# A change to a kernel

A Trainium2 kernel in raw Bass. Each change is traced through the code before it is run; then its result is given, and at the end why.

## The inputs

From the reference program:

~~~python
D_MODEL = 1024
BATCH = 1
SEQ = 1024
DEPTH = 2
DEC_BATCH = 8
DEC_SEQ = 8
PAST_LEN = 8192
PAGE_SIZE = 128
GLA_HEADS = 4
GLA_DK = 32
GLA_DV = 64
GLA_WIDTH = GLA_HEADS * GLA_DV
GLA_LOWRANK = 16
GLA_GATE_TAU = 16.0
GLA_CHUNK = 32
LRU_WIDTH = 256
LRU_BLOCKS = 4
LRU_BLOCK_W = LRU_WIDTH // LRU_BLOCKS
CONV_WIDTH = 4
LRU_C = 8.0
MLA_HEADS = 8
MLA_NOPE = 64
MLA_ROPE = 32
MLA_V = 64
MLA_WIDTH = MLA_HEADS * MLA_V
MLA_Q_LORA = 256
MLA_KV_LORA = 128
ROPE_THETA = 10000.0
ATTN_Q_BLOCK = 128
MIX_WIDTH = GLA_WIDTH + LRU_WIDTH + MLA_WIDTH
D_FF = -(-8 * D_MODEL // (3 * 256)) * 256
DEEPNORM_ALPHA = (2.0 * DEPTH) ** 0.25
DEEPNORM_BETA = (8.0 * DEPTH) ** -0.25
IN_SIZES = (GLA_HEADS * GLA_DK, GLA_HEADS * GLA_DK, GLA_WIDTH, GLA_WIDTH, GLA_LOWRANK,
            LRU_WIDTH, LRU_WIDTH, MLA_Q_LORA, MLA_KV_LORA, MLA_ROPE)
IN_COLS = sum(IN_SIZES)
kernel_name = 'hybrid_gla_rglru_mla_deepnorm_adaln_step'
~~~

The reference program's inputs, by name, type and shape:

~~~text
x_prompt: float32 [1, 1024, 1024]
x_sample: float32 [8, 8, 1024]
c_prompt: float32 [1, 1024]
c_sample: float32 [8, 1024]
state_gla: float32 [2, 8, 4, 32, 64]
state_lru: float32 [2, 8, 256]
state_conv: float32 [2, 8, 3, 256]
cache_ckv: float32 [2, 640, 128, 128]
cache_krope: float32 [2, 640, 128, 32]
page_table: int32 [8, 64]
ln_in_g: float32 [1024]
ln_in_b: float32 [1024]
w_ada: float32 [2, 1024, 6144]
b_ada: float32 [2, 6144]
w_in: float32 [2, 1024, 1712]
gla_w_gate: float32 [2, 16, 128]
gla_b_gate: float32 [2, 128]
gla_norm_g: float32 [2, 64]
lru_conv_w: float32 [2, 4, 256]
lru_conv_b: float32 [2, 256]
lru_w_a: float32 [2, 4, 64, 64]
lru_b_a: float32 [2, 256]
lru_w_x: float32 [2, 4, 64, 64]
lru_b_x: float32 [2, 256]
lru_lambda: float32 [2, 256]
mla_q_norm_g: float32 [2, 256]
mla_w_uq: float32 [2, 256, 8, 96]
mla_kv_norm_g: float32 [2, 128]
mla_w_uk: float32 [2, 128, 8, 64]
mla_w_uv: float32 [2, 128, 8, 64]
w_out: float32 [2, 1024, 1024]
ln1_g: float32 [2, 1024]
ln1_b: float32 [2, 1024]
ffn_w_gu: float32 [2, 1024, 5632]
ffn_w_down: float32 [2, 2816, 1024]
ln2_g: float32 [2, 1024]
ln2_b: float32 [2, 1024]
~~~

## The kernel

This version passes the check below. Parts that the changes do not touch are left out, as marked.

~~~python
from contextlib import ExitStack
import numpy as np
import concourse.bass as bass
from concourse import mybir
F32 = mybir.dt.float32
BF16 = mybir.dt.bfloat16
F32R = mybir.dt.float32r
I32 = mybir.dt.int32
ALU = mybir.AluOpType
ACT = mybir.ActivationFunctionType
AX = mybir.AxisListType
P = 128
D = 1024
KD = D // P
DEPTH = 2
# ... lines 16 to 19 left out
T = TP + TS
NBLK = 9
# ... lines 22 to 35 left out
ALPHA = (2.0 * DEPTH) ** 0.25
# ... lines 37 to 45 left out
Q_ADA, Q_LN1G, Q_LN1B, Q_LN2G, Q_LN2B = 0, 48, 56, 64, 72
Q_CW, Q_CB, Q_BA, Q_BX, Q_LAM, Q_N = 80, 88, 90, 92, 94, 96
M_SH1, M_SC1, M_G1, M_SH2, M_SC2, M_G2 = 0, 8, 16, 24, 32, 40
C_ID, C_GP, C_LP, C_MP, C_GS, C_LS, C_MS, C_BD = 0, 128, 388, 516, 644, 780, 844, 908
C_CM, C_ONE, C_SM, C_RT, C_RC, C_CS, C_RM, C_SEL, C_II, C_N = 1164, 1292, 1420, 1932, 2220, 3308, 3820, 3828, 3837, 3901
# ... lines 51 to 92 left out
def build(nc, a, out, n_phys):
    ctx = ExitStack()
    with ctx:
        base0 = -(-nc.sbuf_base // 64) * 64
        def at(name, off, shape, dt=F32):
            return nc.alloc_sbuf_tensor_at(name, shape, dt, offset=base0 + off)[:]
        o_xt, o_ht, o_c = 0, KD * T * 4, 2 * KD * T * 4
# ... lines 100 to 102 left out
        CST = at("consts", o_c, [P, C_N])
# ... lines 104 to 108 left out
        ADA = at("adaT", o, [P, 48, 9]); o += up(48 * 36)
        PRM = at("params", o, [P, Q_N]); o += up(Q_N * 4)
# ... lines 111 to 138 left out
        def bank(i, n=1):
            return PSUM[:, i:i + n, :].rearrange("p b x -> p (b x)")
# ... lines 141 to 144 left out
        def sem(name):
            s = held[-1].enter_context(nc.semaphore(name))
            taken.append(s.num)
            return s
# ... lines 149 to 172 left out
        def bc(ap, n):
            return ap.unsqueeze(len(ap.shape)).to_broadcast(list(ap.shape) + [n])
# ... lines 175 to 186 left out
        def row_norm(name, y_row, g_row, b_row, added, yc):
# ... lines 188 to 210 left out
            def finish(dve, lk, blk):
# ... lines 212 to 218 left out
                dve.scalar_tensor_tensor(y_row(blk)[0:n], y_row(blk)[0:n], RS[0:n, blk % 2, :], halves(b_row[0:n]),
                                         ALU.mult, ALU.add).then_inc(yc, 1)
# ... lines 221 to 223 left out
        def group_norm(name, zr, g_col, b_col, sh, sc, added, rows_at, back_psum):
# ... lines 225 to 289 left out
            def keep(eng, par, g, c):
# ... lines 291 to 294 left out
                affine(eng, XT[:, c, t0:t0 + w], back_psum(g, c)[:, 0:w], PRM[:, g_col + c:g_col + c + 1],
                       PRM[:, b_col + c:b_col + c + 1]).then_inc(xt[par], 1)
            def modulate(eng, par, g, t0, t1, one=None):
                eng.wait_ge(tb, KD * (g + 1))
                eng.wait_ge(xt[par], 4 * g + 4)
                for k in range(par, KD, 2) if one is None else (par + 2 * one,):
                    affine(eng, HT[:, k, t0:t1], XT[:, k, t0:t1], ADA[:, sc + k, 0:1],
                           ADA[:, sh + k, 0:1]).then_inc(md[par], 1)
            def params(dve):
                dve.tensor_scalar(PRM[:, g_col:g_col + 16], PRM[:, g_col:g_col + 16], ALPHA, None, ALU.mult).then_inc(xd, 1)
                dve.wait_ge(xd, 1)
            def samples(dve):
# ... lines 307 to 310 left out
                dve.tensor_tensor(hs, xs, bc(ADA[:, sc:sc + KD, 1:9], ST), ALU.mult).then_inc(pm, 1)
                dve.wait_ge(pm, 1)
                dve.tensor_tensor(hs, hs, bc(ADA[:, sh:sh + KD, 1:9], ST), ALU.add).then_inc(md[1], 1)
# ... lines 314 to 329 left out
        def modulate_samples(eng, done, sh, sc):
            for c in range(KD):
                hs = HT[:, c, TP:T].rearrange("p (b t) -> p b t", b=SB)
                xs = XT[:, c, TP:T].rearrange("p (b t) -> p b t", b=SB)
                eng.tensor_tensor(hs, xs, bc(ADA[:, sc + c, 1:9], ST), ALU.mult).then_inc(done, 1)
            eng.wait_ge(done, KD)
            for c in range(KD):
                hs = HT[:, c, TP:T].rearrange("p (b t) -> p b t", b=SB)
                eng.tensor_tensor(hs, hs, bc(ADA[:, sh + c, 1:9], ST), ALU.add).then_inc(done, 1)
# ... lines 339 to 355 left out
        def ada_vectors(eng, done, ps, m_0, m_1):
            eng.tensor_tensor(ADA[:, m_0:m_1], ps[:, m_0 * 9:m_1 * 9].rearrange("p (m n) -> p m n", n=9),
                              bc(PRM[:, Q_ADA + m_0:Q_ADA + m_1], 9), ALU.add).then_inc(done, 1)
# ... lines 359 to 364 left out
        def of(name, at=None):
            v = a[name] if name in a else out[name]
            names = "abcdefg"[:len(v.shape) - 1]
            return v[bass.ds(layer[0] if at is None else at, 1)].rearrange(f"o {' '.join(names)} -> (o {names[0]}) {' '.join(names[1:])}")
        layer = [None]
# ... lines 370 to 374 left out
        def ada_quarter(pe, acc, src, k):
            j = k % 4
            return pe.matmul(acc[32 * j:32 * j + 9], CTT[:, k, :], src, start=(k < 4), stop=(k >= 4))
# ... lines 378 to 380 left out
        AEV = at("ada_rows", (end - 1024) // 32 * 32, [P, 256])
        ADA_PAIRS, ADA_BLK = 24, 3
        def ada_row(m):
            return None if m < M_G1 else DEPTH - 1 - layer[0]
        def ada_load(eng, pairs, s_aw, s_aa, done=0):
            for q, p in list(enumerate(pairs))[done:]:
                if q >= NWA:
                    eng.wait_ge(s_aa, q - NWA + 1)
                eng.dma_start(WAN[q % NWA], of("w_ada", ada_row(2 * p))[2 * p:2 * p + 2].rearrange(
                    "m p k n -> p m k n")).then_inc(s_aw[q % NWA], 16)
        def ada_turn(pe, p):
            for m in (2 * p, 2 * p + 1):
                ins = pe.matmul(bank(7)[:, m * 9:m * 9 + 9], AEV[:, (m % 2) * P:(m % 2) * P + P],
                                CST[:, C_SEL:C_SEL + 9], start=True, stop=True)
            return ins
        def ada_pair(pe, pairs, q, s_aw, s_ac, s_aa):
            if q:
                pe.wait_ge(s_ac, q)
                ada_turn(pe, pairs[q - 1])
            pe.wait_ge(s_aw[q % NWA], 16 * (q // NWA + 1))
            for k in range(KD):
                ins = ada_quarter(pe, bank(6)[:, 0:256].rearrange("p (m n) -> p m n", m=2), WAN[q % NWA][:, :, k, :], k)
            ins.then_inc(s_aa, 1)
        def ada_keep(act, q, s_aa, s_ac):
            act.wait_ge(s_aa, q + 1)
            act.copy(AEV, bank(6)[:, 0:256]).then_inc(s_ac, 1)
# ... lines 407 to 418 left out
        assert o_b <= o_tokb - KD * CB * 4 and o_b1 + (KD - KB0) * CB * 4 <= end and o_b1 + KD * P * 4 <= end
        o_raw = (o_b1, o_in, o_in + KD * P * 4)
        o_thi = (o_small, o_in + 2 * KD * P * 4, o_in + 3 * KD * P * 4)
        WTR = [at(f"w_in_T_{i}", o, [P, KD, P]) for i, o in enumerate(o_raw)]
        WTL = [at(f"w_in_T_lo_{i}", o, [P, KD, P]) for i, o in enumerate(o_raw)]
        WTH = [at(f"w_in_T_hi_{i}", o, [P, KD, P]) for i, o in enumerate(o_thi)]
        KRN = at("kr_turned", o_small + KD * P * 4, [P, NBLK, ROPE])
        assert o_small + KD * P * 4 + NBLK * ROPE * 4 <= r1
        o = o_tokb - NBLK * CA * 4 - 2 * T * 4
        assert o >= o_bh
# ... lines 429 to 433 left out
        assert o <= o_tokb - NBLK * CA * 4
        o = o_xt
        XC = at("lru_xc", o, [P, 2, T]); o += up(2 * T * 4)
        o_lr = o
        LR = at("lru_r", o, [P, 2, T]); o += up(2 * T * 4)
        o_li = o
        LI = [at(f"lru_i_{c}", o + c * T * 4, [P, T]) for c in range(2)]
        LV = [at(f"lru_inv_{c}", o + c * T * 4, [P, T]) for c in range(2)]
# ... lines 442 to 448 stand in the diff
        CVO = at("conv_new", o, [P, 2, 9, 3]); o += up(2 * 27 * 4 + 8)
        H0 = at("lru_h0", o, [P, 2, SB]); o += up(2 * SB * 4)
        HN = at("lru_hn", o, [P, 2, 9]); o += up(72 + 24)
        SPL = at("softplus", o, [P, 2, 2]); o += up(32)
        SP8 = at("softplus8", o, [P, 2]); o += up(32)
# ... lines 454 to 459 stand in the diff
        def stage_in():
            s_mm = sem("in_group_done")
# ... lines 462 to 480 stand in the diff
                return at_item[("T", j, 2)] + 1
            s_wb = [sem(f"w_in_B_{k}_in") for k in range(KD)]
            s_wa, s_wt, s_p = sem("w_in_A_in"), [sem(f"w_in_T_{i}_in") for i in range(3)], sem("params_in")
            s_hh, s_hl, s_bh, s_bl, s_ah, s_al, s_th, s_tl = (sem(x) for x in (
                "in_h_rounded", "in_h_rest", "w_B_rounded", "w_B_rest", "w_A_rounded", "w_A_rest", "w_T_rounded", "w_T_rest"))
# ... lines 486 to 491 stand in the diff
            def wbh(k):
# ... lines 493 to 496 left out
            gx = GX.rearrange("p b x -> p (b x)")
            def was_read(eng, g):
                eng.wait_ge(s_ev[reader(g)], rank[g])
            with nc.Block() as block:
                @block.sync
                def _(sp):
                    for k in range(KD):
                        sp.dma_start(WBR[:, k], of("w_in_B")[:, k]).then_inc(s_wb[k], 16)
                    sp.dma_start(WAR, of("w_in_A")).then_inc(s_wa, 16)
                    sp.dma_start(PRM[:, 0:Q_ADA + M_G1], of("params")[:, 0:Q_ADA + M_G1]).then_inc(s_p, 16)
                    sp.dma_start(PRM[:, Q_ADA + M_G1:Q_ADA + 48],
                                 of("params", ada_row(M_G1))[:, Q_ADA + M_G1:Q_ADA + 48]).then_inc(s_p, 16)
                    sp.dma_start(PRM[:, Q_ADA + 48:Q_N], of("params")[:, Q_ADA + 48:Q_N]).then_inc(s_p, 16)
                    sp.dma_start(XKEPT, XT.rearrange("p k t -> p (k t)")).then_inc(s_xs, 16)
                    sp.wait_ge(s_xs, 16)
                    sp.dma_start(WG[0:LOWRANK], of("gla_w_gate")).then_inc(s_wg, 16)
                    sp.dma_start(WG[LOWRANK:LOWRANK + 1], of("gla_b_gate")).then_inc(s_wg, 16)
                    sp.dma_start(CVS, of("conv_state")).then_inc(s_li, 16)
                    sp.dma_start(WLRU, of("w_lru")).then_inc(s_li, 16)
                    sp.dma_start(H0, of("lru_state")).then_inc(s_li, 16)
# ... lines 517 to 522 stand in the diff
                            sp.wait_ge(s_mm, A_END)
                        else:
                            sp.wait_ge(s_mm, t_end(j - 3))
                        sp.dma_start(WTR[j % 3], of("w_in_T")[:, :, i * P:i * P + P]).then_inc(s_wt[j % 3], 16)
                        if j == 0:
                            sp.dma_start(GK, of("mla_kv_norm_g").partition_broadcast(P)).then_inc(s_mg, 16)
                            sp.dma_start(GQ, of("mla_q_norm_g").partition_broadcast(P)).then_inc(s_mg, 16)
                    sp.wait_ge(s_cv, 1)
                    sp.dma_start(of("conv_out"), CVO).then_inc(s_out, 16)
                    sp.wait_ge(s_hn, 1)
                    sp.dma_start(of("lru_out"), HN).then_inc(s_out, 16)
                    sp.wait_ge(s_out, 32)
                    sp.wait_ge(s_p, 48)
                @block.tensor
                def _(pe):
                    def part(g, k):
                        kind, i, n = items[g]
# ... lines 540 to 545 left out
                        wh, wl, w = (WAH[:, k, :], WAL[:, k, :], CA) if kind == "A" else (wbh(k), WBL[:, k, :], CB)
                        return three_passes(pe, bank(g % 8)[0:r, 0:w], HIN[:, k, t0:t0 + r], HIL[:, k, t0:t0 + r],
                                            wh, wl, first, last)
                    def glr_turned(g, x):
                        b0, b1 = GCHUNKS[x]
                        if x == 0:
                            was_read(pe, NBLK - 1)
                            was_read(pe, NBLK - 2)
                        for b in range(b0, b1):
                            n = rows(b)
                            ins = pe.transpose(bank(g % 8)[0:LOWRANK, (b - b0) * P:(b - b0) * P + n], TOKB[0:n, b, 0:LOWRANK],
                                               CST[0:n, C_ID:C_ID + n])
                        return ins
                    def glr_gate(g, x):
                        b0, b1 = GCHUNKS[x]
                        pe.wait_ge(s_wg, 32)
                        was_read(pe, at_item[("G", x, 0)])
                        for b in range(b0, b1):
                            n = rows(b)
# ... lines 565 to 570 stand in the diff
                        pe.wait_ge(s_xc, c + 1)
                        return pe.matmul(bank(g % 8)[:, 0:n], WLRU[:, w, c, :], XC[:, c, t0:t0 + n], start=True, stop=True)
                    for k in range(KD):
                        pe.wait_ge(s_hl, k + 1)
                        pe.wait_ge(s_bl, k + 1)
                        for g in range(8):
                            ins = part(g, k)
                            if k == KD - 1:
                                ins.then_inc(s_mm, 1)
                    for g in range(8, len(items)):
                        kind, i, n = items[g]
                        was_read(pe, g - 8)
                        if kind == "G":
                            ins = glr_turned(g, i)
                        elif kind == "W":
# ... lines 586 to 591 stand in the diff
                            for k in range(KD):
                                if kind == "A" and i == 0:
                                    pe.wait_ge(s_al, k + 1)
                                ins = part(g, k)
                        ins.then_inc(s_mm, 1)
                def read(eng, par, g):
                    def put(o, i, scale=None):
                        if scale is not None and par == 0:
                            return eng.mul(o, i, scale)
                        if scale is not None:
                            return eng.tensor_scalar(o, i, scale, None, ALU.mult)
                        return eng.copy(o, i) if par == 0 else eng.tensor_copy(o, i)
                    kind, i, n = items[g]
                    eng.wait_ge(s_mm, g + 1)
                    ps = bank(g % 8)
                    if kind == "A":
                        ins = put(TOKA[0:rows(i), i, :], ps[0:rows(i), 0:CA])
                    elif kind == "B":
                        ins = put(TOKB[0:rows(i), i, :], ps[0:rows(i), 0:CB])
                    else:
                        t0, w = GROUPS[n]
                        wp = min(t0 + w, TP) - t0
                        i = TSEQ[i]
                        if i == 0:
                            ins = put(GQT[:, t0:t0 + w], ps[:, 0:w], DK ** -0.5)
                        elif i == 1:
                            ins = put(GKT[:, t0:t0 + w], ps[:, 0:w])
                        else:
                            ins = put(LXP[:, i - 2, 3 + t0:3 + t0 + wp], ps[:, 0:wp])
                            if wp < w:
                                ins = put(LXS[:, i - 2, :, 3:3 + ST],
                                          ps[:, wp:w].rearrange("p (b t) -> p b t", b=SB))
                    ins.then_inc(s_ev[par], 1)
                @block.scalar
                def _(act):
# ... lines 627 to 630 left out
                    def latent_squares():
                        act.wait_ge(s_mz, 1)
                        was_read(act, NBLK - 1)
                        was_read(act, NBLK - 2)
# ... lines 635 to 642 left out
                    def glr_kept(g, x):
# ... lines 644 to 646 left out
                        act.wait_ge(s_mm, g + 1)
                        act.copy(GLT[0:LOWRANK, b0 * P:b0 * P + w], bank(g % 8)[0:LOWRANK, 0:w]).then_inc(s_ev[0], 1)
                    def log_gates():
                        act.wait_ge(s_p, 48)
                        lk(act.activation(SPL[:, 0, :], PRM[:, Q_LAM:Q_LAM + 2], ACT.Abs))
                        lk(act.activation(SPL[:, 0, :], SPL[:, 0, :], ACT.Exp, scale=-1.0))
                        for x, (b0, b1) in enumerate(GCHUNKS):
                            n, w = gate_rows(x)
                            g = at_item[("W", x, 0)]
                            act.wait_ge(s_mm, g + 1)
                            ins = act.activation(gx[0:n, b0 * P:b0 * P + w], bank(g % 8)[0:n, 0:w], ACT.Abs)
                        lk(ins)
                        for x, (b0, b1) in enumerate(GCHUNKS):
# ... lines 660 to 663 left out
                        for x, (b0, b1) in enumerate(GCHUNKS):
                            n, w = gate_rows(x)
                            v = gx[0:n, b0 * P:b0 * P + w]
                            act.activation(v, v, ACT.Ln, bias=1.0).then_inc(s_a, 1)
# ... lines 668 to 675 stand in the diff
                        dst, b = ((LR[:, c], Q_BA), (LI[c], Q_BX))[w]
                        if c == 0 and k == 0:
                            was_read(act, at_item[("W", 2, 0)])
                        act.wait_ge(s_mm, g + 1)
                        act.activation(dst[:, t0:t0 + n], bank(g % 8)[:, 0:n], ACT.Sigmoid,
                                       bias=PRM[:, b + c:b + c + 1]).then_inc(s_ev[0], 1)
# ... lines 682 to 695 left out
                            act.activation(LV[c], LV[c], ACT.Exp, scale=-1.0).then_inc(s_lv, 1)
                    def root():
# ... lines 698 to 703 stand in the diff
                        act.wait_ge(s_mm, g + 1)
                        act.activation(LG[:, TSEQ[i] - 4, t0:t0 + w], bank(g % 8)[:, 0:w],
                                       ACT.Gelu_apprx_tanh).then_inc(s_ev[0], 1)
# ... lines 707 to 713 left out
                    for g, (kind, i, n) in enumerate(items):
                        if (kind, i) == ("A", 6):
# ... lines 716 to 718 left out
                        if reader(g) == 0:
                            if kind == "G":
# ... lines 721 to 726 stand in the diff
                                read(act, 0, g)
                        if (kind, i) == ("A", 2):
                            latent_squares()
                        if (kind, i) == ("A", 5):
# ... lines 731 to 738 left out
                def _(dve):
# ... lines 740 to 743 left out
                    def kr_rope():
                        v = CST[:, C_RT:C_RT + NBLK * 32].rearrange("p (b x) -> p b x", b=NBLK)
# ... lines 746 to 749 left out
                        was_read(dve, NBLK - 1)
                        was_read(dve, NBLK - 2)
# ... lines 752 to 756 left out
                        dve.tensor_tensor(k2, k2, KRS[:, 1], ALU.add)
# ... lines 758 to 768 left out
                    def gate_kept(g, x):
                        b0, b1 = GCHUNKS[x]
                        n, w = gate_rows(x)
                        gb = GB.rearrange("p b x -> p (b x)")
# ... lines 773 to 778 stand in the diff
                        lk(dve.tensor_tensor(SP8, SP8, SPL[:, 1, :], ALU.add))
                        lk(dve.tensor_scalar(SP8, SP8, LRU_C, None, ALU.mult))
                    def conv(c):
                        g = at_item[("T", c, 2)]
                        was_read(dve, g)
                        was_read(dve, g - 1)
                        dve.wait_ge(s_st, 1)
                        for sample in (False, True):
                            y, ys = XC[:, c, 0:TP], XC[:, c, TP:T].rearrange("p (b t) -> p b t", b=SB)
                            for kk in range(4):
                                w = PRM[:, Q_CW + 4 * c + kk:Q_CW + 4 * c + kk + 1]
                                x, xs = LXP[:, c, kk:kk + TP], LXS[:, c, :, kk:kk + ST]
                                o_, i_ = (ys, xs) if sample else (y, x)
                                if kk == 0:
                                    lk(dve.tensor_scalar(o_, i_, w, PRM[:, Q_CB + c:Q_CB + c + 1], ALU.mult, ALU.add))
                                else:
                                    ins = dve.scalar_tensor_tensor(o_, i_, w, o_, ALU.mult, ALU.add)
# ... lines 796 to 798 left out
                    def decay(c):
                        was_read(dve, at_item[("L", c, 2)])
# ... lines 801 to 805 left out
                    def scan(c):
# ... lines 807 to 813 left out
                        lk(dve.tensor_tensor(us, us, H0[:, c, :], ALU.add))
                        lk(dve.memset(as_, 0.0))
                        dve.tensor_tensor_scan(XC[:, c], an, u, 0.0, ALU.mult, ALU.add).then_inc(s_h, 1)
# ... lines 817 to 831 left out
                    for g, (kind, i, n) in enumerate(items):
                        if (kind, i) == ("A", 6):
                            split(0)
# ... lines 835 to 841 stand in the diff
                            latent_norms()
                        if (kind, i, n) == ("T", 0, 2):
                            softplus()
                            conv(0)
# ... lines 846 to 851 stand in the diff
                        if (kind, i, n) == ("T", 3, 2):
                            factors()
# ... lines 854 to 856 left out
                def _(pool):
# ... lines 858 to 863 left out
                    pool.wait_ge(s_mm, A_END)
# ... lines 865 to 875 left out
                    for j in range(2):
                        was_read(pool, at_item[("T", j, 2)])
                        was_read(pool, at_item[("T", j, 1)])
# ... lines 879 to 884 left out
                    for c in range(2):
                        was_read(pool, at_item[("L", c, 5)])
# ... lines 887 to 898 left out
        SSC = at("gla_sample_states", o, [P, SB, DV]); o += up(SB * DV * 4)
        Q2M = at("gla_q_by_seq", o, [P, SB, TS]); o += up(SB * TS * 4)
# ... lines 901 to 907 stand in the diff
            s_si, s_out, s_z, s_mx = sem("gla_states_in"), sem("gla_stored"), sem("gla_zeroed"), sem("lru_mixed")
            s_cum, s_cl, s_e, s_f, s_at_, s_am, s_o, s_u, s_uh, s_s, s_bd = (sem(x) for x in (
# ... lines 910 to 912 left out
                "gla_o_copied", "sample_factors", "gla_rms_sum", "gla_rms_root", "gla_gated", "gla_turned",
                "gla_turn_read_act", "gla_turn_read_dve"))
# ... lines 915 to 921 stand in the diff
            assert sum(PER_STEP) == len(pairs)
            def pairs_of(s):
# ... lines 924 to 928 left out
            with nc.Block() as block:
                @block.sync
                def _(sp):
                    ada_load(sp, pairs[:2], s_aw, s_aa)
                    sp.dma_start(SSC, of("gla_state")).then_inc(s_si, 16)
                    ada_load(sp, pairs, s_aw, s_aa, 2)
                    sp.wait_ge(s_s, SMP)
                    sp.dma_start(of("gla_prompt"), SR[:, 4 * SMP % 12]).then_inc(s_out, 16)
                    sp.wait_ge(s_s, NBLK)
                    sp.dma_start(of("gla_sample"), SSC).then_inc(s_out, 16)
# ... lines 939 to 950 left out
                def _(pe):
                    def cumulate(blk):
# ... lines 953 to 957 left out
                        pe.matmul(ps[:, 0:2 * n], GB[0:n, blk, :], CST[0:n, cg:cg + 2 * n], start=True, stop=True)
                        pe.matmul(ps[0:n, 2 * P:3 * P], CST[0:n, cl:cl + n], GB[0:n, blk, :], start=True, stop=True)
# ... lines 960 to 1035 left out
                    pe.wait_ge(s_ac, len(pairs))
                    ada_turn(pe, pairs[-1]).then_inc(s_at, 1)
# ... lines 1038 to 1115 left out
                def _(dve):
                    lk = chain(dve, "gla_dve")
                    dve.memset(bank(6)[:, 0:256], 0.0).then_inc(s_az, 1)
                    def first(blk):
# ... lines 1120 to 1130 left out
                        if blk == SMP:
# ... lines 1132 to 1134 left out
                            dve.tensor_tensor(K2M, K2[0:TS, blk % 2, :].unsqueeze(1).to_broadcast([TS, SB, P]),
                                              bc(CST[0:TS, C_RM:C_RM + SB], P), ALU.mult).then_inc(s_k2, 1)
# ... lines 1137 to 1153 left out
                    def states(blk):
                        dve.wait_ge(s_u, blk + 1)
                        x, ch = EX[:, blk % 2, 2], length(blk)
                        if blk == SMP:
# ... lines 1158 to 1160 left out
                            dve.tensor_tensor(SSC, SSC, bank(4).rearrange("p (b v) -> p b v", b=SB),
                                              ALU.add).then_inc(s_s, 1)
# ... lines 1163 to 1175 left out
                    def squares(i):
# ... lines 1177 to 1182 left out
                        dve.tensor_reduce(GS[:, H_GLA * b0:H_GLA * b1], x.rearrange("p b (h v) -> p (b h) v", h=H_GLA),
                                          AX.X, ALU.add).then_inc(s_n, 1)
# ... lines 1185 to 1222 left out
        HP = H // 2
# ... lines 1224 to 1243 left out
        def stage_mla_prompt():
# ... lines 1245 to 1260 left out
            QORD = (7, 0, 6, 1, 5, 2, 4, 3)
            def probs(i):
                return (PRS if i // 2 % 2 else PRL)[:, i % 2]
            items = [(hp, qb, f) for hp in range(HP) for qb in QORD for f in range(2)]
# ... lines 1265 to 1288 left out
            with nc.Block() as block:
                @block.sync
                def _(sp):
                    sp.dma_start(WUK0, of("mla_w_uk")[:, 0:4 * NOPE]).then_inc(s_inw, 16)
                    sp.dma_start(WUK1, of("mla_w_uk")[:, 4 * NOPE:8 * NOPE]).then_inc(s_inw, 16)
                    sp.dma_start(WUV, of("mla_w_uv")).then_inc(s_inv, 16)
                    sp.dma_start(WUQ, of("mla_w_uq")).then_inc(s_inq, 16)
                    kv, kr = TOKB[:, :, B_KV:B_KV + L], KRN
                    sp.dma_start(of("kr_prompt").rearrange("(b p) l -> p b l", p=P), kr[:, 0:SMP]).then_inc(s_out, 16)
                    sp.dma_start(of("kr_sample"), kr[0:TS, SMP, :]).then_inc(s_out, 16)
                    sp.dma_start(of("ckv_prompt").rearrange("(b p) l -> p b l", p=P), kv[:, 0:SMP]).then_inc(s_out, 16)
                    sp.dma_start(of("ckv_sample"), kv[0:TS, SMP, :]).then_inc(s_out, 16)
# ... lines 1301 to 1304 left out
                def _(pool):
# ... lines 1306 to 1312 left out
                    for n, i in enumerate(on_pool):
# ... lines 1314 to 1318 left out
                        pool.tensor_tensor(QT[64:96, s, t0:t0 + w], QT[64:96, s, t0:t0 + w],
                                           RTMP[64:96, 0:w], ALU.add).then_inc(s_rp, 1)
# ... lines 1321 to 1469 left out
                def _(act):
                    for g in t_act:
                        turned(act, act.copy, g).then_inc(s_ta, 1)
                    def read(i):
                        hp, j = order[i]
                        kind, n, f = proj[j]
                        act.wait_ge(s_pj, i + 1)
                        ps = bank(pbank(i))
                        if hp >= 2 and j == 0:
                            act.wait_ge(s_sc, (hp - 1) * PER)
                        if kind == "q":
                            t0, w = GROUPS[n]
                            ins = act.copy(QT[0:NOPE, 2 * (hp % 2) + f, t0:t0 + w], ps[0:NOPE, 0:w])
                        elif kind == "k":
                            ins = act.copy(KT[0:NOPE, 2 * (hp % 2), n * 512:n * 512 + 512], ps[0:NOPE, :])
                        else:
                            ins = act.copy(QLAT[:, :, 2 * hp + f, :], ps[:, 0:TS].rearrange("p (b t) -> p b t", b=SB))
                        ins.then_inc(s_pa, 1)
# ... lines 1488 to 1522 left out
                def _(dve):
# ... lines 1524 to 1527 left out
                    def read(i):
                        hp, j = order[i]
                        kind, n, f = proj[j]
                        if kind == "l":
                            return
                        dve.wait_ge(s_pj, i + 1)
                        ps = bank(pbank(i))
                        if hp >= 2 and j == 0:
                            dve.wait_ge(s_sc, (hp - 1) * PER)
                        if kind == "k":
                            dve.tensor_copy(KT[0:NOPE, 2 * (hp % 2) + 1, n * 512:n * 512 + 512],
                                            ps[NOPE:P, :]).then_inc(s_pd, 1)
                            return
                        t0, w = GROUPS[n]
                        s, x = 2 * (hp % 2) + f, on_pool.index(i)
                        if x:
                            dve.wait_ge(s_rp, x)
                        if hp >= 2 and n == 2:
                            dve.wait_ge(s_z, 2 + 2 * (hp - 1) + f)
                        dve.tensor_tensor(QT[64:96, s, t0:t0 + w], ps[64:96, 0:w],
                                          CST[64:96, C_RC + t0:C_RC + t0 + w], ALU.mult)
                        dve.tensor_tensor(RTMP[64:96, 0:w], ps[96:128, 0:w],
                                          CST[96:128, C_RC + t0:C_RC + t0 + w], ALU.mult).then_inc(s_pd, 1)
# ... lines 1551 to 1585 left out
                    dve.tensor_tensor(SNEW.rearrange("p b q -> p (b q)"), bank(7)[0:TS, :],
                                      CST[0:TS, C_SM:C_SM + 512], ALU.add).then_inc(s_nc, 1)
# ... lines 1588 to 1615 left out
        def stage_mla_sample():
# ... lines 1617 to 1637 left out
            with nc.Block() as block:
# ... lines 1639 to 1662 left out
                def _(pe):
# ... lines 1664 to 1738 left out
                    pe.transpose(bank(1)[:, 0:SB], HMX[:, 2, :], CST[0:SB, C_ID:C_ID + SB]).then_inc(s_fp, 1)
# ... lines 1740 to 1800 left out
                def _(dve):
# ... lines 1802 to 1806 left out
                    dve.tensor_tensor(SN2, SNEW, bc(NMR[0:TS, :, 0], TS), ALU.subtract).then_inc(s_nx, 1)
# ... lines 1808 to 1822 left out
                    def accumulate(s):
# ... lines 1824 to 1828 left out
                        dve.scalar_tensor_tensor(ACC[:, b, :], ACC[:, b, :], ALR[:, s:s + 1],
                                                 bank(7)[:, (s % 2) * L:(s % 2) * L + L], ALU.mult, ALU.add).then_inc(s_acc, 1)
# ... lines 1831 to 1862 left out
                    dve.tensor_tensor(ACC, ACC, bc(FND[:, 0, :], L), ALU.mult).then_inc(s_f, 1)
# ... lines 1864 to 1974 left out
        def stage_out_ffn():
            s_ow = [sem(f"w_out_{k}_in") for k in range(KD)]
            s_om, s_ev = sem("out_group_done"), sem("out_added")
# ... lines 1978 to 1990 left out
            def out_added(eng, blk):
                if blk in (0, 4):
                    eng.wait_ge(s_ev, 3 * KD if blk else KD)
# ... lines 1994 to 2006 left out
            with nc.Block() as block:
# ... lines 2008 to 2058 left out
                def _(pe):
# ... lines 2060 to 2087 left out
                    def products(m):
                        pb = m // NF
                        w = HALVES[pb][0][1]
                        for i in range(7):
                            j = 7 * m + i
                            if m == 0 and i == 0:
                                pe.wait_ge(s_ev, 3 * KD)
# ... lines 2095 to 2157 left out
                    for u in range(2 * KD):
                        pe.wait_ge(s_ev, u + 1 if u < 4 else KD + u - 3)
# ... lines 2160 to 2343 left out
                def _(dve):
# ... lines 2345 to 2422 left out
                    def step(m, i):
# ... lines 2424 to 2433 left out
                        if i == 1:
# ... lines 2435 to 2437 left out
                            dve.tensor_tensor(u2, p, u1, ALU.add).then_inc(s_u2, 1)
                            if m > m0:
                                acts_rest(m - 1)
                        if i == 2:
                            dve.wait_ge(s_u2, m + 1)
                            dve.tensor_tensor(u3, p, u2, ALU.add).then_inc(s_u3, 1)
                        if i == 3:
                            dve.wait_ge(s_u3, m + 1)
                            dve.tensor_tensor(UTS[:, 2:4, 0:w], p.unsqueeze(1).to_broadcast([P, 2, w]), UTS[:, 1:4:2, 0:w],
                                              ALU.add).then_inc(s_c22, 1)
                        if i == 4:
                            dve.tensor_tensor(u1, p, u1, ALU.add).then_inc(s_c11, 1)
                        if i == 5:
                            dve.wait_ge(s_c22, m + 1)
                            dve.tensor_tensor(u3, p, u3, ALU.add).then_inc(s_c21, 1)
                        if i == 6:
                            dve.wait_ge(s_c22, m + 1)
                            dve.tensor_tensor(u2, p, u2, ALU.add).then_inc(s_c12, 1)
# ... lines 2456 to 2502 left out
                    def residual_summed(q, ps, c, span):
# ... lines 2504 to 2507 left out
                        if q == QH:
                            dve.wait_ge(s_ev, 3 * KD)
# ... lines 2510 to 2622 left out
        def stage_start():
# ... lines 2624 to 2638 left out
            def keep(eng, g, f):
# ... lines 2640 to 2642 left out
                f(XT[:, c, t0:t0 + w], back_bank(g)[:, 0:w], PRM[:, Q_LN1G + c:Q_LN1G + c + 1],
                  PRM[:, Q_LN1B + c:Q_LN1B + c + 1]).then_inc((ea, ed)[g % 2], 1)
            with nc.Block() as block:
                @block.sync
                def _(sp):
                    sp.dma_start(CROW, a["c_rows"]).then_inc(s_cr, 16)
                    sp.dma_start(CST[:, 0:P], a["consts"][:, 0:P]).then_inc(s_id, 16)
                    sp.dma_start(PRM[:, Q_LN1G:Q_LN1G + 16], a["ln_in"]).then_inc(s_ln, 16)
# ... lines 2651 to 2653 left out
                    sp.dma_start(CST[:, C_SEL:C_N], a["consts"][:, C_SEL:C_N]).then_inc(s_sel, 16)
# ... lines 2655 to 2657 left out
                    sp.dma_start(PRM[:, Q_ADA:Q_ADA + 48], a["params"][DEPTH - 1, :, Q_ADA:Q_ADA + 48]).then_inc(s_ap, 16)
                    sp.dma_start(IBASE, a["idx_base"]).then_inc(s_pt, 16)
                    sp.dma_start(PT, a["page_of"]).then_inc(s_pt, 16)
                    sp.dma_start(CST[:, P:C_SEL], a["consts"][:, P:C_SEL]).then_inc(s_rest, 16)
# ... lines 2662 to 2732 left out
                def _(dve):
# ... lines 2734 to 2780 left out
                    dve.tensor_tensor(hs, xs, bc(ADA[:, M_SC1:M_SC1 + KD, 1:9], ST), ALU.mult).then_inc(pm, 1)
# ... lines 2782 to 2878 left out
~~~

## The check

Each version is built for the chip and then run in the instruction-level simulator with its race detector on. The run must end, and the outputs must be finite and agree with the reference within bounds. A version can fail by a data race, a semaphore race, a deadlock, NaN or inf, wrong values, a read of memory that it has not written, or a refusal by the build. The simulator fills memory that was never written with NaN and refuses most reads of bytes that still belong to an earlier tile. The race detector takes semaphore waits and drains, with what follows from them, as order. Queue order serves between TensorE's matmuls and transposes, except in the row-tile case below; on another engine it does not order a compute instruction's write after an earlier compute instruction's read, whatever the distance. It also counts as data races, when nothing orders them, two engines on one PSUM bank and 32-partition quadrant, reads included; two matmuls from different row tiles of one tiling mode into one bank and quadrant; and two Pool instructions in which different Q7 cores both read or both write the same 16 partitions, the cores being counted from each operand's start partition. A wait on an engine's compute instruction covers its earlier compute instructions. Most reads of SBUF or PSUM bytes last written under another tensor's name are refused, padding included.

## Change 1, to the kernel above

~~~diff
--- before.py
+++ after.py
@@ -442,7 +442,7 @@
         o += up(2 * T * 4)
         GB = at("log_forget", o, [P, NBLK, P]); o += up(NBLK * P * 4)
         GLT = at("glrT", o_lr, [LOWRANK + 1, T])
-        GX = at("gate_tmp", o_li, [P, NBLK, P])
+        GX = at("gate_tmp", o_lr + T * 4, [P, NBLK, P])
         LA = at("lru_a", o_lxp, [P, 2, T])
         WLRU = at("w_lru", o, [P, 2, 2, P]); o += up(4 * P * 4)
         CVS = at("conv_state", o, [P, 2, SB, 3]); o += up(2 * SB * 3 * 4)
@@ -454,6 +454,11 @@
         WG = at("gla_w_gate", o, [LOWRANK + 1, P]); o += up(P * 4)
         GN = at("gla_norm_g", o, [P, DV]); o += up(DV * 4)
         assert o <= o_xt + KD * T * 4
+        WAE = [at(f"w_ada_early_{i}", o, [P, 2, KD, P]) for i, o in enumerate((o_xt, o_lr + T * 4 + NBLK * P * 4))]
+        assert 2 * T * 4 >= 8 * KD * P and o_lr + T * 4 + NBLK * P * 4 + 8 * KD * P <= o_li + 2 * T * 4
+        NEARLY = 8
+        def first_pair():
+            return M_G1 // 2 if layer[0] == DEPTH - 1 else 0
         TSEQ = (2, 3, 0, 1, 4, 5)
         NT = len(TSEQ)
         GCHUNKS = [(0, 4), (4, 8), (8, NBLK)]
@@ -462,19 +467,30 @@
             s_mg, s_ms, s_mr, s_mz, s_mk, s_mn = (sem(x) for x in (
                 "mla_norms_in", "mla_squares_summed", "mla_root", "latent_rows_zeroed", "q_norm_scaled", "latents_normed"))
             s_ev = (sem("in_read_act"), sem("in_read_dve"))
-            items = [("B", b, 0) for b in range(NBLK)] + [("A", b, 0) for b in range(2)]
-            items += [("G", x, 0) for x in range(3)] + [("A", b, 0) for b in range(2, 5)]
-            items += [("W", x, 0) for x in range(3)] + [("A", b, 0) for b in range(5, NBLK)]
+            items = [("B", b, 0) for b in range(NBLK)]
+            for b in range(NBLK):
+                items += [("A", b, 0)]
+                if b == 1:
+                    items += [("G", x, 0) for x in range(3)]
+                if b == 4:
+                    items += [("W", x, 0) for x in range(3)]
+                if b >= 2:
+                    items += [("Q", b - 2, 0)]
+                if b >= 1:
+                    items += [("P", b - 1, 0)]
             for j in range(NT):
-                items += [("T", j, n) for n in range(3)]
+                for n in range(3):
+                    items += [("T", j, n)]
+                    if (j, n) == (0, 0):
+                        items += [("Q", NEARLY - 1, 0)]
                 if j in (1, 2):
                     items += [("L", j - 1, k) for k in range(6)]
             at_item = {x: g for g, x in enumerate(items)}
             def reader(g):
                 kind, i, n = items[g]
-                if kind in "GL" or kind == "T" and i >= 4:
+                if kind in "GLP" or kind == "T" and i >= 4:
                     return 0
-                return 1 if kind == "W" else (i + n if kind == "T" else i) % 2
+                return 1 if kind in "WQ" else (i + n if kind == "T" else i) % 2
             rank = [sum(reader(x) == reader(g) for x in range(g + 1)) for g in range(len(items))]
             B_END, A_END = NBLK, at_item[("A", NBLK - 1, 0)] + 1
             def t_end(j):
@@ -486,6 +502,7 @@
             s_xs, s_wg, s_li, s_out, s_g1, s_z, s_st, s_cv = (sem(x) for x in (
                 "residual_stored", "gate_weights_in", "lru_weights_in", "lru_stored", "glrT_ones", "gv_gg_zeroed",
                 "conv_state_placed", "conv_rows_kept"))
+            s_pw = [sem("w_ada_early_0_in"), sem("w_ada_early_1_in")]
             s_a, s_sp, s_xc, s_l, s_la, s_thn, s_ln, s_lv, s_lf, s_lq, s_ix, s_h, s_hn, s_sw = (sem(x) for x in (
                 "gate_abs_ln", "softplus_done", "xc_ready", "decay_log", "decay_exp", "lru_tanh", "lru_log", "lru_inverse",
                 "lru_factor", "lru_root", "lru_ix", "lru_h", "lru_last", "gate_silu"))
@@ -517,6 +534,13 @@
                     sp.dma_start(GN, of("gla_norm_g").partition_broadcast(P)).then_inc(s_li, 16)
                     for j in range(NT):
                         i = TSEQ[j]
+                        if j == 1:
+                            for q in range(NEARLY):
+                                m = 2 * (first_pair() + q)
+                                if q >= 2:
+                                    sp.wait_ge(s_mm, at_item[("P", q - 2, 0)] + 1)
+                                sp.dma_start(WAE[q % 2], of("w_ada", ada_row(m))[m:m + 2].rearrange(
+                                    "m p k n -> p m k n")).then_inc(s_pw[q % 2], 16)
                         if j == 0:
                             sp.wait_ge(s_mm, B_END)
                         elif j < 3:
@@ -565,6 +589,18 @@
                             ins = pe.matmul(bank(g % 8)[0:n, (b - b0) * P:(b - b0) * P + P], GLT[:, b * P:b * P + n], WG,
                                             start=True, stop=True)
                         return ins
+                    def ada_early(g, q):
+                        pe.wait_ge(s_pw[q % 2], 16 * (q // 2 + 1))
+                        acc = bank(g % 8)[:, 0:2 * P].rearrange("p (m n) -> p m n", m=2)
+                        for k in range(KD):
+                            ins = ada_quarter(pe, acc, WAE[q % 2][:, :, k, :], k)
+                        return ins
+                    def ada_early_turned(g, q):
+                        was_read(pe, at_item[("P", q, 0)])
+                        for m in range(2):
+                            ins = pe.matmul(bank(g % 8)[:, m * 9:m * 9 + 9], AEV[:, m * P:m * P + P],
+                                            CST[:, C_SEL:C_SEL + 9], start=True, stop=True)
+                        return ins
                     def lru_gate(g, c, k):
                         w, (t0, n) = k // 3, GROUPS[k % 3]
                         pe.wait_ge(s_li, 64)
@@ -586,6 +622,10 @@
                             ins = glr_gate(g, i)
                         elif kind == "L":
                             ins = lru_gate(g, i, n)
+                        elif kind == "P":
+                            ins = ada_early(g, i)
+                        elif kind == "Q":
+                            ins = ada_early_turned(g, i)
                         else:
                             if kind == "T" and n == 0:
                                 pe.wait_ge(s_tl, i + 1)
@@ -668,8 +708,8 @@
                         act.activation(SPL[:, 1, :], SPL[:, 0, :], ACT.Ln, bias=1.0).then_inc(s_sp, 1)
                     def silu():
                         act.wait_ge(s_z, 1)
-                        was_read(act, A_END - 1)
-                        was_read(act, A_END - 2)
+                        was_read(act, at_item[("A", NBLK - 1, 0)])
+                        was_read(act, at_item[("A", NBLK - 2, 0)])
                         act.activation(TOKA[:, :, 256:512], TOKA[:, :, 256:512], ACT.Silu).then_inc(s_sw, 1)
                     def sigmoid(g, c, k):
                         w, (t0, n) = k // 3, GROUPS[k % 3]
@@ -698,6 +738,11 @@
                         for c in range(2):
                             act.wait_ge(s_lf, c + 1)
                             act.activation(LR[:, c], LR[:, c], ACT.Sqrt).then_inc(s_lq, 1)
+                    def ada_rows(g, q):
+                        if q:
+                            act.wait_ge(s_mm, at_item[("Q", q - 1, 0)] + 1)
+                        act.wait_ge(s_mm, g + 1)
+                        act.copy(AEV, bank(g % 8)[:, 0:2 * P]).then_inc(s_ev[0], 1)
                     def gelu(g, i, n):
                         t0, w = GROUPS[n]
                         act.wait_ge(s_mn, 1)
@@ -721,6 +766,8 @@
                                 glr_kept(g, i)
                             elif kind == "L":
                                 sigmoid(g, i, n)
+                            elif kind == "P":
+                                ada_rows(g, i)
                             elif kind == "T" and i >= 4:
                                 gelu(g, i, n)
                             else:
@@ -773,6 +820,12 @@
                         dve.wait_ge(s_a, x + 1)
                         dve.scalar_tensor_tensor(gb[0:n, b0 * P:b0 * P + w], bank(g % 8)[0:n, 0:w], 0.0,
                                                  gx[0:n, b0 * P:b0 * P + w], ALU.min, ALU.subtract).then_inc(s_ev[1], 1)
+                    def ada_columns(g, q):
+                        m = 2 * (first_pair() + q)
+                        dve.wait_ge(s_p, 48)
+                        dve.wait_ge(s_mm, g + 1)
+                        dve.tensor_tensor(ADA[:, m:m + 2], bank(g % 8)[:, 0:18].rearrange("p (m n) -> p m n", n=9),
+                                          bc(PRM[:, Q_ADA + m:Q_ADA + m + 2], 9), ALU.add).then_inc(s_ev[1], 1)
                     def softplus():
                         dve.wait_ge(s_sp, 1)
                         lk(dve.tensor_scalar(SP8, PRM[:, Q_LAM:Q_LAM + 2], -1.0, 0.0, ALU.mult, ALU.max))
@@ -835,7 +888,12 @@
                         if kind == "T" and n == 0 and i + 1 < NT:
                             split(i + 1)
                         if reader(g) == 1:
-                            gate_kept(g, i) if kind == "W" else read(dve, 1, g)
+                            if kind == "W":
+                                gate_kept(g, i)
+                            elif kind == "Q":
+                                ada_columns(g, i)
+                            else:
+                                read(dve, 1, g)
                         if (kind, i) == ("A", 3):
                             kr_rope()
                         if (kind, i) == ("A", 7):
@@ -846,6 +904,9 @@
                         if (kind, i, n) == ("T", 1, 2):
                             conv(1)
                         if (kind, i, n) == ("T", 2, 1):
+                            if M_SC1 // 2 < first_pair() + NEARLY <= M_G1 // 2:
+                                dve.tensor_scalar(ADA[:, M_SC1:M_SC1 + 8, :], ADA[:, M_SC1:M_SC1 + 8, :], 1.0, 1.0 / ALPHA,
+                                                  ALU.add, ALU.mult)
                             decay(0)
                         if (kind, i, n) == ("T", 3, 0):
                             decay(1)
@@ -901,7 +962,7 @@
         K2M = at("gla_k_by_seq", o, [TS, SB, P]); o += up(SB * P * 4)
         GS = at("gla_rms", o, [P, NBLK * H_GLA]); o += up(NBLK * 16)
         assert o <= (end - 1024) // 32 * 32, (o, end)
-        ADA_PER_STEP = {24: (1, 2, 3, 3, 3, 3, 3, 3, 2, 1), 16: (1, 2, 2, 2, 2, 2, 2, 2, 1, 0)}
+        ADA_PER_STEP = {16: (1, 2, 2, 2, 2, 2, 2, 2, 1, 0), 8: (1, 1, 1, 1, 1, 1, 1, 1, 0, 0)}
         SQUARES_AT, RMS_AT, GATED_AT = (6, 9), (6, 9), (7, 10)
         TURN_BANK = (0, 1, 2, 4, 5, 6)
         def stage_gla():
@@ -915,7 +976,7 @@
             s_aw = [sem(f"w_ada_pair_{i}_in") for i in range(NWA)]
             s_aa, s_ac, s_at, s_av = sem("ada_rows_in_psum"), sem("ada_rows_kept"), sem("ada_turned"), sem("ada_ready")
             s_az = sem("ada_bank_zero")
-            pairs = range(M_G1 // 2 if layer[0] == DEPTH - 1 else 0, ADA_PAIRS)
+            pairs = range(first_pair() + NEARLY, ADA_PAIRS)
             PARTS = [(0, 4), (4, 7), (7, NBLK)]
             turns = [(c, b0, b1) for b0, b1 in PARTS for c in range(2)]
             PER_STEP = ADA_PER_STEP[len(pairs)]
~~~

### Trace

1. The diff in order. GX moves to `o_lr + T * 4`. WAE[0] and WAE[1] are placed at `o_xt` and `o_lr + T*4 + NBLK*P*4`; `NEARLY = 8` and `first_pair()` are added. The item list gains P (ada rows, read by act) and Q (turn, read by dve), with `reader` extended. `s_pw` is new. SP gains eight WAE loads before WTR[1]. PE gains `ada_early` and `ada_early_turned`. `silu` names A8 and A7 directly. Act gains `ada_rows`, which writes AEV. DVE gains `ada_columns` and a scaling of SC1. GLA's `pairs` and ADA_PER_STEP shrink.

2. Space, in bytes from o_lr, with T = 1088. GLT is 0..4352, GX 4352..8960, WAE[1] 8960..17152, LR 0..8704, LI/LV 8704..17408. WAE[0] takes 8192 of XC's 8704. GX and WAE[1] touch but do not overlap. Both asserts hold: 8704 >= 8192 and 17152 <= 17408.

3. The items by hand. B0..B8 are 0..8, A0 9, A1 10, G 11..13, P0 14, A2 15, Q0 16, P1 17, A3 18, Q1 19, P2 20, A4 21, W 22..24, Q2 25, P3 26, A5 27, Q3 28, P4 29, A6 30, Q4 31, P5 32, A7 33, Q5 34, P6 35, A8 36, Q6 37, P7 38, T00 39, Q7 40, T01 41, T02 42. A_END is 37, just past A8, so the WTR[1] load still follows the last A matmul.

4. Can WAE overwrite live XT bytes? SP waits `s_xs, 16` after storing XT, and `s_mm, B_END` before WTR[0], ahead of the first WAE load. The slot for q=2 waits s_mm >= 15 (P0) and q=7 waits 33 (P5). `s_pw[q % 2]` then has one DMA in flight, since P(q-2) itself waited for the previous 16. For q=6 PE waits 64 on slot 0, the fourth load. Counts agree.

5. Who overwrites WAE and GX later? conv(0) writes XC after `was_read` of T02, whose reader act waited s_mm >= 43, past P7. `sigmoid` writes LI under s_mm of an L item, also past P7. LR and LI bytes over GX follow `was_read(act, W2)`, which is incremented by DVE's `gate_kept`, the last reader of GX. GLT's PE reads are before that too. These close.

6. Does the P copy read PSUM that nobody wrote? `ada_quarter` writes only rows 32j..32j+8, while `act.copy(AEV, bank(g % 8)[:, 0:2 * P])` reads all 128, and GLA's zeroing memset has no counterpart here. The P banks are 6, 1, 4, 2, 5, 0, 3, 6. B0..B7 each wrote 128 rows by CB columns of banks 0..7, and CB holds at least q 256 plus kv 128, so columns 0..255 are written. The other rows hold finite older products, PSUM being one tensor. C_SEL picks nine columns' worth of rows; with zero on the unused rows, as its role requires, finite leftovers vanish.

7. Written bits. `start=(k < 4)` fires once per quadrant j = 0..3, and k = 4..7 accumulates in the same quadrants. The Trainium skill's PSUM page gives the zero region as bank times written quadrant, so the four starts do not disturb one another. The two Q matmuls use disjoint columns 0..8 and 9..17 and do not accumulate, so the second start loses nothing.

8. Bank reuse. P0 (14, bank 6) waits the reader of 6; Q0 (16, bank 0) waits the reader of 8. Act reads P and DVE reads Q only after s_mm g+1, and PE returns after `was_read(pe, g - 8)`. No engine pair meets in a bank.

9. AEV. Act's copy for q waits s_mm of Q(q-1); that PE item had waited for the s_ev of P(q-1). Both write-after-read and write-after-write are ordered.

10. Does a cycle form around W? DVE's W0 waits s_a, produced by act's `log_gates` near A5. Act first needs P3 (26), hence Q2 (25) on PE. PE 25 needs the readers of 17 and P2 (act), 26 needs A3 (dve, before W), 27 needs Q1 (dve, before W). Act therefore reaches `log_gates`; PE 30 then waits for W0 and gets it. SP's q=3 load waits only for P1.

11. The end of the run. DVE's split(1) before T00 needs WTR[1], which follows the q=7 load (P5 done) and A_END. PE reaches 42 needing only the reader of 34, handled before split(1). P7 has its weights after P5. No cycle.

12. ADA contents. On layer 0 early m is 0..15 with `ada_row` None; on layer 1 it is 16..31 with row 0. These match PRM's DMA split at M_G1, and `s_p, 48` covers PRM. The printed users of the old SH1/SC1 are in earlier stages; no printed line of stage_in reads ADA otherwise.

13. The SC1 scaling on DVE reads what `ada_columns` wrote on the same engine. By the Trainium skill's VectorE page the DRAIN after each op does not make a same-engine read-after-write safe; the check wants a wait or an explicit drain. conv(0) executes `was_read(dve, g - 1)` for T01, a DVE read ranked after Q7, so the wait covers all Q writes before item T(2,1). The condition 4 < 8 <= 8 holds on layer 0; on layer 1, 16 <= 8 fails.

14. `silu` formerly used A_END - 2, which would now be Q6; the new lines name A8 and A7, one per reader. The waits remain right.

15. GLA. Layer 0 has pairs 8..23, 16 in all: 1 + 2*7 + 1 + 0 = 16. Layer 1 has 16..23: eight ones = 8. Both keys exist. Whether the GLA code skips scaling SC1 when pairs start at 8 is in omitted lines; the old layer 1 already started at 8 without SC1, so a start of 8 was met before.

16. AEV lies in the last 1024 bytes before `end`. Does it meet WTR[0]/WTL[0] at o_b1..o_b1+4096, or other tenants of stage_in? The printed assert only bounds these by `end`; the value of o_b1 is left out. If only the rounded B weights reach there, P0 comes after all B matmuls, and that closes. An overlap with WTR[0] cannot be shown from printed lines.

17. Weighing: no certain fault was found. The riskiest new access is the unfenced-looking SC1 scaling, closed by conv(0)'s wait on T01's read; next is the full-height PSUM copy, closed by B0..B7. The residual risk is AEV's placement during stage_in and unseen GLA lines, where a race or wrong values would show. The forecast is a pass.

Verdict before the run: it passes the check (chance of passing: 75 in 100).

### Result

The version passed the check.

## Why change 1 passed

A near version failed with a data race:

~~~text
RaceCondition: Single-core race (core 0)
READ(gv_gg_72) without proper synchronization with prior op WRITE(gv_gg_72) which is DVE instruction #143, but this READ is only synchronized with DVE instructions through #142.
Prior Instruction I-2206 : DVE TensorCopy wait:S[in_group_done]>=34 out=[dt.float32@gv_gg_72_set+3584:[[4608, 128], [1, 512]]] in=[dt.float32@psum_set+512:[[4096, 128], [1, 512]]]  update:S[in_read_dve]++1
Current Instruction I-2023 : ACT Activation wait:S[in_read_act]>=19 out=[dt.float32@gv_gg_72_set+256:[[4608, 128], [512, 9], [1, 256]]] in=[dt.float32@gv_gg_72_set+256:[[4608, 128], [512, 9], [1, 256]], 0, 1, 0] func=ActivationFunctionType.Silu  update:S[gate_silu]++1
~~~

From that version to this one:

~~~diff
--- before.py
+++ after.py
@@ -709,6 +709,6 @@
                     def silu():
                         act.wait_ge(s_z, 1)
-                        was_read(act, A_END - 1)
-                        was_read(act, A_END - 2)
+                        was_read(act, at_item[("A", NBLK - 1, 0)])
+                        was_read(act, at_item[("A", NBLK - 2, 0)])
                         act.activation(TOKA[:, :, 256:512], TOKA[:, :, 256:512], ACT.Silu).then_inc(s_sw, 1)
                     def sigmoid(g, c, k):
~~~

The easiest place to break is `silu`, which rewrites columns 256:512 of all nine `TOKA` blocks in place. The last two blocks are copied by different engines: A8 (item 36) by ScalarE, A7 (item 33) by VectorE.

`A_END` is 37. The near version's `was_read(act, A_END - 1)` still means item 36. Its `was_read(act, A_END - 2)` means item 35, which the new list makes P6, read by ScalarE and 19th in `s_ev[0]`. The message shows exactly `S[in_read_act]>=19` on the Silu. Nothing there waits for A7's VectorE copy. The blamed write fits A7: it waits `in_group_done` >= 34, writes at +3584 = 7*512, and reads PSUM at +512, bank 1 = 33 % 8.

The passing line `was_read(act, at_item[("A", NBLK - 2, 0)])` resolves to item 33, so ScalarE waits `s_ev[1]` >= 16, the count A7's copy brings. Before the change A7 and A8 were adjacent items, so `A_END - 2` was A7.

The deciding rule, from the check, is that semaphore waits order one engine's read after another's write. The code supplies the ranks.

On a chip. No chip run of this version is shown, and a pass in the simulator leaves that open.

The trace in hindsight. The forecast was right. Step 14 decided it: it saw that the new lines name A8 and A7, one per reader. Its words "A_END - 2, which would now be Q6" are false: that is item 35, P6, read by ScalarE; Q6 is item 37, read by VectorE. With Q6 the wait would have covered A7's earlier copy, so the misnaming hid the danger, and the last step did not rank it.

Step 11, "PE reaches 42 needing only the reader of 34", is false: before that, Q7 (item 40) also waits for P7's read (item 38).

Step 6's CB width and C_SEL zeros, step 10's place for `log_gates`, step 15's SC1 handling and step 16's AEV placement rested on left-out lines. The pass settles these for the simulator only.

To carry over. When a change interleaves new items into a numbered work list, recompute every wait written as an offset from an end index, and check which item it now names and which engine's semaphore that selects.
